# A change to a kernel

A Trainium2 kernel in Tile for eight cores. Each change is traced through the code before it is run; then its result is given, and at the end why.

## The inputs

From the reference program:

~~~python
D_MODEL = 1024
BATCH = 1
SEQ = 256
DEPTH = 1
RMS_EPS = 1e-6
NEG_INF = -1e30
SSD_EXPAND = 2
SSD_D_INNER = SSD_EXPAND * D_MODEL
SSD_HEAD_DIM = 64
SSD_N_HEADS = SSD_D_INNER // SSD_HEAD_DIM
SSD_N_GROUPS = 8
SSD_D_STATE = 128
SSD_CONV = 4
SSD_CHUNK = 128
SSD_GN = SSD_N_GROUPS * SSD_D_STATE
SSD_CONV_DIM = SSD_D_INNER + 2 * SSD_GN
ATT_HEAD_DIM = 64
ATT_N_HEADS = 16
ATT_WIDTH = ATT_N_HEADS * ATT_HEAD_DIM
MOBA_BLOCK = 256
MOBA_TOPK = 3
ATT_Q_BLOCK = 128
ROPE_THETA = 500000.0
ROT_DIM = ATT_HEAD_DIM // 4
FFN_HIDDEN = 2816
FFN_CONV = 3
IN_SIZES = (SSD_D_INNER, SSD_CONV_DIM, SSD_N_HEADS, ATT_WIDTH, ATT_WIDTH, ATT_WIDTH, 2 * D_MODEL)
IN_DIM = int(sum(IN_SIZES))
IN_OFFSETS = tuple(int(v) for v in np.cumsum(IN_SIZES)[:-1])
kernel_name = "hybrid_ssd_moba_convffn_block"
_drawn_inputs = setup_float32
def setup_float32(seed: int = 0) -> dict:
    key = jax.random.key(0)
    ks = jax.random.split(key, 20)
    f32 = jnp.float32
    def nrm(k, shape, scale):
        return jax.random.normal(k, shape, f32) * scale
    L = DEPTH
    dt0 = jnp.exp(jax.random.uniform(ks[5], (L, SSD_N_HEADS), f32, np.log(1e-3), np.log(1e-1)))
    return {
        "x": nrm(ks[0], (BATCH, SEQ, D_MODEL), 1.0),
        "norm1_w": 1.0 + nrm(ks[1], (L, D_MODEL), 0.02),
        "w_in": nrm(ks[2], (L, D_MODEL, IN_DIM), D_MODEL ** -0.5),
        "b_gate": nrm(ks[3], (L, 2 * D_MODEL), 0.01),
        "ssd_conv_w": nrm(ks[4], (L, SSD_CONV, SSD_CONV_DIM), SSD_CONV ** -0.5),
        "ssd_conv_b": nrm(ks[6], (L, SSD_CONV_DIM), 0.01),
        "ssd_dt_bias": dt0 + jnp.log(-jnp.expm1(-dt0)),
        "ssd_a_log": jnp.log(jax.random.uniform(ks[7], (L, SSD_N_HEADS), f32, 1.0, 16.0)),
        "ssd_d": 1.0 + nrm(ks[8], (L, SSD_N_HEADS), 0.01),
        "ssd_norm_w": 1.0 + nrm(ks[9], (L, SSD_D_INNER), 0.02),
        "w_ssd_proj": nrm(ks[10], (L, SSD_D_INNER, D_MODEL), SSD_D_INNER ** -0.5),
        "w_att_proj": nrm(ks[11], (L, ATT_WIDTH, D_MODEL), ATT_WIDTH ** -0.5),
        "w_out": nrm(ks[12], (L, D_MODEL, D_MODEL), D_MODEL ** -0.5),
        "norm2_w": 1.0 + nrm(ks[13], (L, D_MODEL), 0.02),
        "w_ffn_up": nrm(ks[14], (L, D_MODEL, 2 * FFN_HIDDEN), D_MODEL ** -0.5),
        "ffn_conv_w": nrm(ks[15], (L, FFN_CONV, FFN_HIDDEN), FFN_CONV ** -0.5),
        "ffn_conv_b": nrm(ks[16], (L, FFN_HIDDEN), 0.01),
        "w_ffn_down": nrm(ks[17], (L, FFN_HIDDEN, D_MODEL), FFN_HIDDEN ** -0.5),
        "norm_f_w": 1.0 + nrm(ks[18], (D_MODEL,), 0.02),
    }
def setup_float32(seed=0):
    import zlib
    import numpy as np
    out = dict(_drawn_inputs(seed))
    spreads = {}
    factors = {'norm1_w': 3.098,
     'b_gate': 8.0,
     'ssd_conv_b': 7.258,
     'ssd_d': 64.0,
     'ssd_norm_w': 5.329,
     'norm2_w': 3.991,
     'ffn_conv_b': 24.192,
     'norm_f_w': 8.43}
    for name, (base, spread) in spreads.items():
        noise = np.random.default_rng([zlib.crc32(name.encode()), seed]).standard_normal(out[name].shape)
        drawn = base * np.exp(spread * noise) if base else spread * noise
        out[name] = __import__('jax').numpy.asarray(drawn.astype(out[name].dtype))
    for name, factor in factors.items():
        out[name] = (out[name] * factor).astype(out[name].dtype)
    return out
def setup_inputs():
    return {k: jnp.asarray(v).astype(jnp.bfloat16) for k, v in setup_float32(0).items()}
~~~

## The kernel

This version passes the check below. Parts that the changes do not touch are left out, as marked.

~~~python
from contextlib import ExitStack
import numpy as np
import ml_dtypes
from concourse import mybir, bass
SH8 = ("core_a", "core_b", "hbm")
G = [list(range(8))]
A = mybir.AluOpType
F = mybir.ActivationFunctionType
BF = mybir.dt.bfloat16
F32 = mybir.dt.float32
EPS = 1e-6
def input_shard_spec():
    return {
        "ssd_norm_w": (None, SH8),
        "ssd_a_log": (None, SH8),
        "ssd_d": (None, SH8),
        "ssd_dt_bias": (None, SH8),
        "w_ssd_proj": (None, None, SH8),
        "w_att_proj": (None, None, SH8),
        "w_out": (None, None, SH8),
        "ffn_conv_w": (None, None, SH8),
        "ffn_conv_b": (None, SH8),
        "w_ffn_down": (None, SH8, None),
    }
def _consts():
    i = np.arange(128)
    ident = (i[:, None] == i[None, :]).astype(np.float32)
    tri = (i[:, None] <= i[None, :]).astype(np.float32)
    strict = (i[:, None] > i[None, :]).astype(np.float32)
    ones = np.ones((128, 128), np.float32)
    neg = np.where(i[None, :] > i[:, None], -1e30, 0.0).astype(np.float32)
    perm = np.zeros((128, 128), np.float32)
    for h in range(2):
        for d in range(8):
            perm[h * 64 + d + 8, h * 64 + d] = -1.0
            perm[h * 64 + d, h * 64 + d + 8] = 1.0
    blk = (i[:64, None] // 4 == i[None, :64] // 4).astype(np.float32)
    fold = (3 + 4 * (i[:, None] % 16) == np.arange(67)[None, :]).astype(np.float32)
    inv = np.float32(500000.0) ** (-np.arange(0, 16, 2, dtype=np.float32) / np.float32(16))
    ang = np.arange(256, dtype=np.float32)[None, :] * inv[:, None]
    cos = np.ones((128, 256), np.float32)
    sin = np.zeros((128, 256), np.float32)
    for h in range(2):
        for half in range(2):
            cos[h * 64 + half * 8:h * 64 + half * 8 + 8] = np.cos(ang)
            sin[h * 64 + half * 8:h * 64 + half * 8 + 8] = np.sin(ang)
    rest = np.concatenate([tri, ones, tri, strict, neg, perm, cos, sin], axis=1)
    return ident.astype(ml_dtypes.bfloat16), rest.astype(ml_dtypes.bfloat16), blk, fold.astype(ml_dtypes.bfloat16)
def kernel(tc, ins, outs):
    nc = tc.nc
    V, S, PL, PE, SP = nc.vector, nc.scalar, nc.gpsimd, nc.tensor, nc.sync
# ... lines 52 to 56 left out
    with tc.sbuf_pool(name="sb", bufs=1) as sb, tc.psum_pool(name="ps", bufs=4) as pp:
        def T(shape, dtype, name):
            return sb.tile(shape, dtype, name=name)
        def bank(shape, dtype, name):
            nb[0] += 1
            tag = "b0" if nb[0] % 2 or nb[1] else "b1"
            return pp.tile(shape, dtype, name=name, tag=tag)
        nb = [0, 0]
        mm = PE.matmul
        att_all = [T([128, 8, 128], BF, f"att_all{t}") for t in range(2)]
        ssd_all = [T([128, 8, 256], BF, f"ssd_all{t}") for t in range(2)]
        mrg_all = [T([128, 8, 128], BF, f"mrg_all{t}") for t in range(2)]
        x1_all = T([128, 8, 256], BF, "x1_all")
        ss_all = T([128, 8, 2], F32, "ss_all")
        red = [T([128, 1024], BF, f"red{t}") for t in range(2)]
        fin = [T([64, 8, 256], BF, f"fin{t}") for t in range(2)]
        with tc.collective(
            replica_groups=G,
            shared_outs=[att_all[0][:], att_all[1][:], ssd_all[0][:], ssd_all[1][:], mrg_all[0][:], mrg_all[1][:], x1_all[:], ss_all[:], red[0][:], red[1][:], fin[0][:], fin[1][:]],
            sems=14,
        ) as cc, ExitStack() as es:
            def gather(dst, src, i, pat="R (q k) f -> S (R q) k f"):
                inc = cc.remote_dma_broadcast_einops(dst, src, remote_sem=cc.sems[i], repeat=pat, sizes={"k": 8} if "k" in pat else None)
                cc.wait_inc(cc.sems[i], inc, acquire=[dst])
            def row_diag(r, name):
                dg = T([128, 2, 2, 128], BF, "dg_" + name)
                rh = T([128, 2], BF, "rh_" + name)
                rl = T([128, 2], F32, "rl_" + name)
                V.tensor_copy(rh[:], r[:])
                for t in range(2):
                    V.tensor_scalar(dg[:, 0, t, :], ident[:], r[:, t:t + 1], None, A.mult)
                V.tensor_tensor(rl[:], r[:], rh[:], A.subtract)
                for t in range(2):
                    V.tensor_scalar(dg[:, 1, t, :], ident[:], rl[:, t:t + 1], None, A.mult)
                return dg
            def row_bcast(dg, name):
                ps = bank([128, 256], F32, "rs_" + name)
                for i in range(2):
                    mm(ps[:], lhsT=ones_b[:], rhs=dg[:, i, :, :], start=(i == 0), stop=(i == 1))
                return ps
            def warm(n):
                wb = bank([128, 512], F32, "warm")
                for _ in range(n):
                    mm(wb[:], lhsT=wsrc[:, 0:128], rhs=wsrc[:], start=True, stop=True)
            def bc2(ap, n=2):
                return ap.unsqueeze(1).to_broadcast([ap.shape[0], n, ap.shape[1]])
# ... lines 103 to 141 left out
            def wload(name, off, n):
                t = T([128, 8, n], BF, "w_" + name)
                SP.dma_start(out=t[:], in_=w_in[:, bass.ds(pid * n + off, n)].rearrange("(k p) c -> p k c", p=128))
                return t
# ... lines 146 to 163 left out
            w_gs = wload("gs", 9248, 128)
            w_ga = wload("ga", 10272, 128)
            w_ssd = T([128, 2, 8, 128], BF, "w_ssd")
            ssw = ins["w_ssd_proj"]
            for i in range(2):
                SP.dma_start(out=w_ssd[:, i, :, :].rearrange("p k c -> p (k c)"),
                             in_=bass.AP(tensor=ssw.tensor if hasattr(ssw, "tensor") else ssw, offset=i * 16384, ap=[[32768, 8], [1024, 16], [1, 1024]]))
            w_att = T([128, 8, 128], BF, "w_att")
            SP.dma_start(out=w_att[:], in_=ins["w_att_proj"][0].rearrange("(p k) c -> p k c", k=8))
            w_oc = T([128, 8, 128], BF, "w_oc")
            x_sl = T([128, 2, 128], BF, "x_sl")
            w_ua = T([128, 8, 352], BF, "w_ua")
            w_ug = T([128, 8, 352], BF, "w_ug")
            w_dn = T([128, 3, 1024], BF, "w_dn")
            fold = T([128, 67], BF, "fold")
            blk = T([64, 64], F32, "blk")
            nfw = T([64, 256], BF, "nfw")
            SP.dma_start(out=x_sl[:], in_=xin[:, bass.ds(pid * 128, 128)].rearrange("(t p) c -> p t c", p=128))
            def load_ua(k):
                SP.dma_start(out=w_ua[:, k:k + 4, :], in_=up[k * 128:k * 128 + 512, bass.ds(pid * 352, 352)].rearrange("(k p) c -> p k c", p=128))
            def load_ug(k):
                SP.dma_start(out=w_ug[:, k:k + 4, :], in_=up[k * 128:k * 128 + 512, bass.ds(pid * 352 + 2816, 352)].rearrange("(k p) c -> p k c", p=128))
            load_ua(0)
            SP.dma_start(out=w_oc[:], in_=ins["w_out"][0].rearrange("(p k) c -> p k c", k=8))
            def late_loads0():
                V.tensor_copy(w_ua[0:1, 4, 0:2], ya[0:1, 0:2])
                load_ua(4)
            def late_loads1():
                V.tensor_copy(w_ug[0:1, 0, 0:2], mg[0:1, 0:2])
                load_ug(0)
            def late_loads2():
                V.tensor_copy(w_ug[0:1, 4, 0:2], sss[0:1, :])
                load_ug(4)
                SP.dma_start(out=w_dn[:, 0:2, :], in_=dn[0:256, :].rearrange("(k p) c -> p k c", p=128))
                SP.dma_start(out=w_dn[0:96, 2, :], in_=dn[256:352, :])
                SP.dma_start(out=blk[:], in_=d_blk[:, :])
                SP.dma_start(out=fold[:], in_=d_fold[:, :])
                SP.dma_start(out=nfw[:], in_=bass.AP(tensor=nf.tensor, offset=nf.offset, ap=[[0, 16], [256, 4], [1, 256]]))
# ... lines 202 to 216 left out
            e_t = T([128, 4], F32, "e_t")
            V.memset(e_t[:], float(np.e))
            ones_b = T([128, 128], BF, "ones_b")
            V.memset(ones_b[:], 1.0)
            cin = T([128, 4, 260], BF, "cin")
            V.memset(cin[:, :, 0:4], 0.0)
            abuf = T([128, 3, 258], BF, "abuf")
            V.memset(abuf[:, :, 0:2], 0.0)
            sel = T([128, 1024], BF, "sel")
            PL.memset(sel[:], 0.0)
            negw = T([128, 384], BF, "negw")
            V.memset(negw[:, 0:128], 0.0)
            warm(7)
            ss1 = T([128, 2], F32, "ss1")
            junk0 = T([128, 1024], BF, "junk0")
# ... lines 232 to 235 left out
            for t in range(2):
                if t == 1:
                    PE.transpose(vp[:], vec1[:], ident[0:8, 0:8])
                for k in range(8):
                    PE.transpose(tps[k // 2][:, k % 2, t * 128:t * 128 + 128], x[:, t, k * 128:k * 128 + 128], ident[:])
            V.scalar_tensor_tensor(junk1[:], x[:, 0, :], 1.0, x[:, 0, :], A.mult, A.mult, accum_out=ss1[:, 0:1])
            S.activation(junk0[:], x[:, 1, :], F.Square, accum_out=ss1[:, 1:2])
            n1w = T([128, 8], F32, "n1w")
# ... lines 244 to 260 left out
            KORD = (2, 0, 1, 3, 6, 4, 5, 7)
            def proj(dst, w, c0, n=128, part=(0, 8)):
                for i, k in list(enumerate(KORD))[part[0]:part[1]]:
                    mm(dst, lhsT=w[:, k, c0:c0 + n], rhs=xT[:, k, :], start=(i == 0), stop=(i == 7))
            def proj_tok(dst, w, ts=(0, 1)):
                for t in ts:
                    for k in range(8):
                        mm(dst[:, t, :], lhsT=xT[:, k, t * 128:t * 128 + 128], rhs=w[:, k, :], start=(k == 0), stop=(k == 7))
# ... lines 269 to 303 left out
            for i in range(2):
                V.tensor_tensor(zz[:, i, :], zps[i][:], rb[:], A.mult)
                S.activation(zs[:, i, :], zz[:, i, :], F.Silu)
            dA = T([128, 2, 4], F32, "dA")
            V.scalar_tensor_tensor(dA[:], dt[:], -1.0, ea[:].unsqueeze(1).to_broadcast([128, 2, 4]), A.mult, A.mult)
            cact = T([128, 4, 256], BF, "cact")
            def conv(j):
                cv = bank([128, 256], F32, "cv")
                for tap in range(4):
                    mm(cv[:], lhsT=diag[:, j * 4 + tap, :], rhs=cin[:, j, 1 + tap:257 + tap], start=(tap == 0), stop=(tap == 3))
                S.activation(cact[:, j, :], cv[:], F.Silu, bias=vc[:, j, 4:5])
            for tap in range(4):
                PL.tensor_tensor(diag[:, 12 + tap, :], ident[:], vc[:, 3, tap:tap + 1].to_broadcast([128, 128]), A.mult)
            for b in range(1, 3):
                PL.tensor_copy(negw[:, b * 128:b * 128 + 128], neg)
            diagD = T([128, 2, 128], BF, "diagD")
            for t in range(2):
                PL.tensor_tensor(diagD[:, t, :], ident[:], dcol[:, t:t + 1].to_broadcast([128, 128]), A.mult)
            R0 = T([128, 4, 256], BF, "R0")
            R1 = T([128, 4, 128], BF, "R1")
            LA = T([128, 4, 256], BF, "LA")
            LB = T([128, 4, 128], BF, "LB")
            qk = T([128, 2, 256], BF, "qk")
            sAs = []
            def r01(h):
                V.tensor_scalar(R0[:, h, :], tri_ones, dA[:, 0, h:h + 1], None, A.mult)
                V.tensor_scalar(R1[:, h, :], tri, dA[:, 1, h:h + 1], None, A.mult)
            def seg(hh):
                sA = bank([128, 2, 256], F32, "sA")
                mm(sA[:], lhsT=strict, rhs=R0[:, hh * 2:hh * 2 + 2, :], start=True, stop=False)
                mm(sA[:, :, 128:256], lhsT=ones, rhs=R1[:, hh * 2:hh * 2 + 2, :], start=False, stop=True)
                sAs.append(sA)
# ... lines 336 to 363 left out
            MA = T([128, 4, 256], BF, "MA")
            MB = T([128, 4, 128], BF, "MB")
# ... lines 366 to 369 left out
            def evac_qk(i, src):
                V.tensor_tensor(qk[:, i, :], src, rb[:], A.mult)
                PL.tensor_tensor(t1[:, i, :], qk[:, i, :], cos, A.mult)
            def rot_mm(i):
                rps.append(bank([128, 256], F32, "rp"))
                mm(rps[i][:], lhsT=perm, rhs=qk[:, i, :], start=True, stop=True)
            def rot(i):
                V.tensor_tensor(t2[:, i, :], rps[i][:], sin, A.mult)
                V.tensor_tensor(qr[:, i, :], t1[:, i, :], t2[:, i, :], A.add)
# ... lines 379 to 401 left out
            def y_mm(t):
                yp = bank([128, 256], F32, "yp")
                yps.append(yp)
                mm(yp[:], lhsT=diagD[:, t, :], rhs=cact[:, t, :], start=True, stop=False, skip_group_check=True)
                for hh in range(2):
                    h = t * 2 + hh
                    mm(yp[hh * 64:hh * 64 + 64, :], lhsT=xdt[:, 0, h, :], rhs=MA[:, h, :], start=False, stop=False, skip_group_check=True)
                    mm(yp[hh * 64:hh * 64 + 64, 128:256], lhsT=xdt[:, 1, h, :], rhs=MB[:, h, :], start=False, stop=True, skip_group_check=True)
            y_mm(0)
            rot_mm(1)
            y_mm(1)
            scs = [bank([128, 384], F32, f"sc{h}") for h in range(2)]
            for h in range(2):
                mm(scs[h][:], lhsT=ident[:], rhs=negw[:], start=True, stop=False, skip_group_check=True)
            lvp = bank([128, 3, 6], BF, "lvp")
            for j in range(3):
                PE.transpose(lvp[:, j, :], lvec[:, j * 128:j * 128 + 128], ident[0:6, 0:6])
            vpj = bank([128, 2, 128], F32, "vpj")
            ssb = bank([128, 256], F32, "ssb")
            V.tensor_tensor(yz[:, 0, :], yps[0][:], zs[:, 0, :], A.mult)
            V.tensor_tensor(t2[:, 1, :], rps[1][:], sin, A.mult)
            V.tensor_tensor(yz[:, 1, :], yps[1][:], zs[:, 1, :], A.mult)
            for i in range(2):
                V.tensor_tensor(qr[:, i, :], t1[:, i, :], t2[:, i, :], A.add)
            for t in range(2):
                S.activation(sq[:, t, :], yz[:, t, :], F.Square)
            vl = T([128, 3, 6], F32, "vl")
            V.tensor_copy(vl[:], lvp[:])
            hv = T([128, 3, 2], F32, "hv")
            V.tensor_scalar(hv[:], vl[:, :, 4:6], 0.5, None, A.mult)
            nm = T([128, 4], F32, "nm")
            rs = T([128, 4], F32, "rs")
            ri = T([128, 4], F32, "ri")
            P = T([128, 2, 384], BF, "P")
            def score(h):
                hs = slice(h * 64, h * 64 + 64)
                mm(scs[h][:, 0:256], lhsT=qr[hs, 0, 128:256], rhs=qr[hs, 1, :], start=False, stop=True, skip_group_check=True)
                mm(scs[h][:, 256:384], lhsT=qr[hs, 0, 0:128], rhs=qr[hs, 1, 0:128], start=False, stop=True, skip_group_check=True)
            def vmm(t, k0, k1):
                for k in range(k0, k1):
                    mm(vpj[:, t, :], lhsT=xT[:, k, t * 128:t * 128 + 128], rhs=w_v[:, k, :], start=(k == 0), stop=(k == 7))
            vmm(0, 0, 4)
            mm(ssb[:], lhsT=ones, rhs=sq[:, 0, :], start=True, stop=False)
            score(0)
            mm(ssb[:], lhsT=ones, rhs=sq[:, 1, :], start=False, stop=True)
            vmm(0, 4, 8)
            score(1)
            vmm(1, 0, 8)
            lgs = T([128, 256], F32, "lgs")
            rgb = T([128, 256], BF, "rgb")
            S.activation(lgs[:], ssb[:], F.Ln, bias=epst[:], scale=1.0 / 256)
            S.activation(rgb[:], lgs[:], F.Exp, scale=-0.5)
            SPAN = ((256, 384), (0, 256))
            yn = T([128, 2, 256], BF, "yn")
            def negmax(h, t):
                lo, hi = SPAN[t]
                V.tensor_reduce(nm[:, h * 2 + t:h * 2 + t + 1], scs[h][:, lo:hi], mybir.AxisListType.X, A.max, negate=True)
            def expo(h, t):
                lo, hi = SPAN[t]
                S.activation(P[:, h, lo:hi], scs[h][:, lo:hi], F.Exp, bias=nm[:, h * 2 + t:h * 2 + t + 1], accum_out=rs[:, h * 2 + t:h * 2 + t + 1])
            def ynorm(t):
                V.tensor_tensor(yn[:, t, :], yw[:, t, :], rgb[:], A.mult)
                gather(ssd_all[t][:], yn[:, t, :], [1, 7][t])
            negmax(0, 0)
            negmax(0, 1)
            for t in range(2):
                V.tensor_scalar(yw[:, t, :], yz[:, t, :], vl[:, t, 5:6], None, A.mult)
            expo(0, 0)
            expo(0, 1)
            negmax(1, 1)
            expo(1, 1)
            ynorm(0)
            negmax(1, 0)
            expo(1, 0)
            ynorm(1)
            gtp = [bank([128, 256], F32, f"gtp{i}") for i in range(2)]
            PT = T([128, 2, 384], BF, "PT")
            avps = [bank([128, 128], F32, f"avp{t}") for t in range(2)]
            vv = T([128, 2, 128], BF, "vv")
            proj(gtp[0][:], w_gs, 0)
            proj(gtp[1][:], w_ga, 0, part=(0, 6))
            gg = T([128, 2, 256], F32, "gg")
            th = T([128, 2, 256], BF, "th")
            gt = T([128, 2, 256], BF, "gt")
            for h in range(2):
                if h == 0:
                    V.reciprocal(ri[:, 0:2], rs[:, 0:2])
                for t in ((0, 1) if h == 0 else (1, 0)):
                    lo, hi = SPAN[t]
                    u = h * 2 + t
                    if h == 1:
                        V.reciprocal(ri[:, u:u + 1], rs[:, u:u + 1])
                    V.tensor_scalar(P[:, h, lo:hi], P[:, h, lo:hi], ri[:, u:u + 1], None, A.mult)
                ptp = bank([128, 384], BF, "ptp")
                for b, c in enumerate((2, 0, 1)):
                    PE.transpose(ptp[:, b * 128:b * 128 + 128], P[:, h, c * 128:c * 128 + 128], ident[:])
                if h == 0:
                    for t in range(2):
                        S.activation(vv[:, t, :], vpj[:, t, :], F.Copy, scale=r1[:, t:t + 1])
                    S.copy(PT[:, h, :], ptp[:])
                    S.activation(dumo[:], dum[:], F.Silu)
                    proj(gtp[1][:], w_ga, 0, part=(6, 8))
                else:
                    V.tensor_tensor(gg[:, 0, :], gtp[0][:], rb[:], A.mult)
                    V.tensor_copy(PT[:, h, :], ptp[:])
                    V.tensor_tensor(gg[:, 1, :], gtp[1][:], rb[:], A.mult)
            psd = bank([128, 256], F32, "psd")
            def psd_mm(k0, k1):
                for k in range(k0, k1):
                    mm(psd[:], lhsT=w_ssd[:, k // 8, k % 8, :], rhs=ssd_all[k // 8][:, k % 8, :], start=(k == 0), stop=(k == 15))
            psd_mm(0, 2)
            ya = T([128, 256], BF, "ya")
            for t in range(2):
                for h in range(2):
                    hs = slice(h * 64, h * 64 + 64)
                    for b in range(t + 1):
                        mm(avps[t][hs, :], lhsT=vv[:, b, hs], rhs=PT[:, h, (t + b) * 128:(t + b) * 128 + 128], start=(b == 0), stop=(b == t), skip_group_check=True)
                ts = slice(t * 128, t * 128 + 128)
                V.tensor_copy(ya[:, ts], avps[t][:])
                gather(att_all[t][:], ya[:, ts], [0, 11][t])
            late_loads0()
            V.tensor_copy(sel[:, bass.ds(pid_v * 128, 128)], ident[:])
            for i in range(2):
                S.activation(th[:, i, :], gg[:, i, :], F.Tanh, bias=hv[:, i, 0:1], scale=0.5)
            V.tensor_scalar(gt[:], th[:], 0.5, 0.5, A.mult, A.add)
            psd_mm(2, 16)
            ms = T([128, 256], BF, "ms")
            V.tensor_tensor(ms[:], psd[:], gt[:, 0, :], A.mult)
            pas = [bank([128, 128], F32, f"pa{t}") for t in range(2)]
            ma = T([128, 256], BF, "ma")
            mg = T([128, 256], BF, "mg")
            for t in range(2):
                ts = slice(t * 128, t * 128 + 128)
                for k in range(8):
                    mm(pas[t][:], lhsT=w_att[:, k, :], rhs=att_all[t][:, k, :], start=(k == 0), stop=(k == 7))
# ... lines 537 to 545 left out
            dps = [[pp.tile([128, 512], F32, name=f"dp{t}{c}", tag="b1") for c in range(2)] for t in range(2)]
# ... lines 547 to 549 left out
            x1w = T([128, 256], BF, "x1w")
            sq2 = T([128, 256], BF, "sq2")
            x1b = T([128, 256], BF, "x1b")
            ssp = bank([128, 2], F32, "ssp")
            for t in range(2):
                ts = slice(t * 128, t * 128 + 128)
                for k in range(8):
                    mm(x1ps[t][:], lhsT=w_oc[:, k, :], rhs=mrg_all[t][:, k, :], start=False, stop=(k == 7))
                V.tensor_scalar(x1w[:, ts], x1ps[t][:], vl[:, 2, 4:5], None, A.mult)
                gather(x1_all[:, :, ts], x1w[:, ts], [3, 13][t], "R p f -> S p R f")
                S.activation(sq2[:, ts], x1ps[t][:], F.Square)
                S.copy(x1b[:, ts], x1ps[t][:])
            for t in range(2):
                if t == 1:
                    for u in range(2):
                        mm(ssp[:, u:u + 1], lhsT=sq2[:, u * 128:u * 128 + 128], rhs=ones[:, 0:1], start=True, stop=True)
                for c in range(2):
                    mm(dps[t][c][:], lhsT=x1b[:, t * 128:t * 128 + 128], rhs=sel[:, c * 512:c * 512 + 512], start=True, stop=False)
            sss = T([128, 2], F32, "sss")
            V.tensor_scalar(sss[:], ssp[:], 128 * EPS, None, A.add)
            late_loads2()
            gather(ss_all[:], sss[:], 4, "R p f -> S p R f")
            warm(1)
            ss2 = T([128, 2], F32, "ss2")
            V.tensor_reduce(ss2[:], ss_all[:].rearrange("p r t -> p t r"), mybir.AxisListType.X, A.add)
            r2 = T([128, 2], F32, "r2")
            r2h = T([128, 2], BF, "r2h")
            r2l = T([128, 2], F32, "r2l")
            dg2 = T([128, 2, 2, 128], BF, "dg2")
            PL.tensor_tensor(r2[:], ss2[:], mhalf[:], A.pow)
            PL.tensor_copy(r2h[:], r2[:])
            PL.tensor_tensor(r2l[:], r2[:], r2h[:], A.subtract)
            for i, r in enumerate((r2, r2l)):
                for t in range(2):
                    V.tensor_scalar(dg2[:, i, t, :], ident[:], r[:, t:t + 1], 32.0, A.mult, A.mult)
            sa = T([128, 3, 256], BF, "sa")
            cu = T([128, 2, 3, 256], BF, "cu")
            gn = T([128, 3, 256], BF, "gn")
            hid = T([128, 3, 256], BF, "hid")
            cps = [128, 128, 96]
            rb2 = T([128, 256], F32, "rb2")
            def up_mm(dst, w, j, k0=0, k1=8):
                n = cps[j]
                for k in range(k0, k1):
                    mm(dst[0:n, :], lhsT=w[:, k, j * 128:j * 128 + n], rhs=x1_all[:, k, :], start=(k == 0), stop=(k == 7))
            def taps01(j):
                n = cps[j]
                for tap in range(2):
                    S.activation(cu[0:n, tap, j, :], abuf[0:n, j, tap:tap + 256], F.Copy, scale=vl[0:n, j, tap:tap + 1])
            def tap2(j):
                n = cps[j]
                V.scalar_tensor_tensor(cu[0:n, 0, j, :], abuf[0:n, j, 2:258], vl[0:n, j, 2:3], cu[0:n, 0, j, :], A.mult, A.add)
            def add(j, nxt=()):
                n = cps[j]
                V.tensor_tensor(cu[0:n, 1, j, :], cu[0:n, 0, j, :], cu[0:n, 1, j, :], A.add)
                for i in nxt:
                    taps01(i)
                S.activation(sa[0:n, j, :], cu[0:n, 1, j, :], F.Silu, bias=vl[0:n, j, 3:4])
            def evac(j):
                n = cps[j]
                V.tensor_tensor(abuf[0:n, j, 2:258], aps[j][0:n, :], rb2[0:n, :], A.mult)
            gps = []
            def gate_mm(j):
                gps.append(bank([128, 256], F32, "gpf"))
                up_mm(gps[j], w_ug, j)
            def gate(j):
                n = cps[j]
                V.tensor_tensor(gn[0:n, j, :], gps[j][0:n, :], rb2[0:n, :], A.mult)
            def hidden(j):
                n = cps[j]
                V.tensor_tensor(hid[0:n, j, :], sa[0:n, j, :], gn[0:n, j, :], A.mult)
            def down(j, t, cs=(0, 1)):
                n = cps[j]
                for c in cs:
                    mm(dps[t][c][:], lhsT=hid[0:n, j, t * 128:t * 128 + 128], rhs=w_dn[0:n, j, c * 512:c * 512 + 512], start=False, stop=(j == 2))
            aps = []
            rbp2 = bank([128, 256], F32, "rs_n2")
            for j in range(3):
                aps.append(bank([128, 256], F32, "ap"))
            for t in range(2):
                ts = slice(t * 128, t * 128 + 128)
                for k in range(8):
                    mm(aps[0][:, ts], lhsT=w_ua[:, k, 0:128], rhs=x1_all[:, k, ts], start=(t == 0 and k == 0), stop=(k == 7), skip_group_check=True)
            up_mm(aps[1], w_ua, 1, 0, 6)
            for i in range(2):
                mm(rbp2[:], lhsT=ones_b[:], rhs=dg2[:, i, :, :], start=(i == 0), stop=(i == 1))
            up_mm(aps[1], w_ua, 1, 6, 8)
            up_mm(aps[2], w_ua, 2)
            V.tensor_copy(rb2[:], rbp2[:])
            gate_mm(0)
            gate_mm(1)
# ... lines 641 to 650 left out
            add(0)
            gate(0)
            tap2(1)
            add(1)
            S.activation(sa[0:96, 2, :], cv[:], F.Silu, bias=vl[0:96, 2, 3:4])
            hidden(0)
            gate(1)
            hidden(1)
            gate(2)
            hidden(2)
            S.preload_act_table_set("natural_log_exp_and_others")
            for j in range(3):
                down(j, 0)
            for c in range(2):
                for j in range(3):
                    down(j, 1, (c,))
            part = T([128, 2, 1024], BF, "part")
            def scatter(t, lo, hi, i):
                inc = cc.remote_dma_broadcast_einops(
                    red[t][:, lo:hi], part[:, t, lo:hi], remote_sem=cc.sems[i], rearrange="R (S q) f -> S (R q) f")
                cc.wait_inc(cc.sems[i], inc, acquire=[red[t][:, lo:hi]])
            for t in range(2):
                V.tensor_copy(part[:, t, 0:512], dps[t][0][:])
                if t == 1:
                    scatter(1, 0, 512, 8)
                S.copy(part[:, t, 512:1024], dps[t][1][:])
                if t == 1:
                    scatter(1, 512, 1024, 9)
                else:
                    scatter(0, 0, 1024, 5)
            fps = [bank([64, 256], F32, f"fp{t}") for t in range(2)]
            def fold_mm(t, c):
                mm(fps[t][:], lhsT=fold[:, 3 - c:67 - c], rhs=red[t][:, c * 256:c * 256 + 256], start=(c == 0), stop=(c == 3))
            s4 = T([64, 2], F32, "s4")
            fj = T([64, 2, 256], F32, "fj")
            q3 = T([64, 2], F32, "q3")
# ... lines 687 to 689 left out
            def sumsq(t):
                S.activation(fj[:, t, :], fps[t][:], F.Square, accum_out=s4[:, t:t + 1])
                bps.append(bank([64, 1], F32, "bp"))
                mm(bps[t][:], lhsT=blk[:], rhs=s4[:, t:t + 1], start=True, stop=True)
            def finish(t):
                S.activation(q3[:, t:t + 1], bps[t][:], F.Ln, bias=epst[0:64, :], scale=1.0 / 1024)
                S.activation(r3[:, t:t + 1], q3[:, t:t + 1], F.Exp, scale=-0.5)
                V.scalar_tensor_tensor(fo[:, t, :], fps[t][:], r3[:, t:t + 1], nfw[:], A.mult, A.mult)
                gather(fin[t][:], fo[:, t, :], [6, 10][t], "R p f -> S p R f")
            for c in range(4):
                fold_mm(0, c)
            for c in range(2):
                fold_mm(1, c)
# ... lines 703 to 708 left out
            for t in range(2):
                SP.dma_start(
                    out=bass.AP(tensor=outs[0].tensor if hasattr(outs[0], "tensor") else outs[0], offset=t * 131072, ap=[[256, 64], [16384, 8], [1, 256]]),
                    in_=fin[t][:])
~~~

## The check

Each version is built for the chip and then run in the instruction-level simulator with its race detector on. The run must end, and the outputs must be finite and agree with the reference within bounds. A version can fail by a data race, a semaphore race, a deadlock, NaN or inf, wrong values, a read of memory that it has not written, or a refusal by the build. The simulator fills memory that was never written with NaN and refuses most reads of bytes that still belong to an earlier tile. Tile gives a tile its slot at its first write; tiles of one tag take their slots in the order in which the code first writes them, while other ready work may be reordered; a deadlock over slots is found when the kernel is built.

## Change 1, to the kernel above

~~~diff
--- before.py
+++ after.py
@@ -45,6 +45,9 @@
             cos[h * 64 + half * 8:h * 64 + half * 8 + 8] = np.cos(ang)
             sin[h * 64 + half * 8:h * 64 + half * 8 + 8] = np.sin(ang)
     rest = np.concatenate([tri, ones, tri, strict, neg, perm, cos, sin], axis=1)
+    j = np.arange(64)
+    res = [((i[:, None] % 16 == j[None, :] // 4) & (i[:, None] // 16 == 2 * (j[None, :] % 4) + o)).astype(np.float32) for o in range(2)]
+    fold = np.concatenate([fold] + res, axis=1)
     return ident.astype(ml_dtypes.bfloat16), rest.astype(ml_dtypes.bfloat16), blk, fold.astype(ml_dtypes.bfloat16)
 def kernel(tc, ins, outs):
     nc = tc.nc
@@ -69,11 +72,12 @@
         x1_all = T([128, 8, 256], BF, "x1_all")
         ss_all = T([128, 8, 2], F32, "ss_all")
         red = [T([128, 1024], BF, f"red{t}") for t in range(2)]
+        res = T([128, 2, 128], BF, "res")
         fin = [T([64, 8, 256], BF, f"fin{t}") for t in range(2)]
         with tc.collective(
             replica_groups=G,
-            shared_outs=[att_all[0][:], att_all[1][:], ssd_all[0][:], ssd_all[1][:], mrg_all[0][:], mrg_all[1][:], x1_all[:], ss_all[:], red[0][:], red[1][:], fin[0][:], fin[1][:]],
-            sems=14,
+            shared_outs=[att_all[0][:], att_all[1][:], ssd_all[0][:], ssd_all[1][:], mrg_all[0][:], mrg_all[1][:], x1_all[:], ss_all[:], red[0][:], red[1][:], res[:], fin[0][:], fin[1][:]],
+            sems=15,
         ) as cc, ExitStack() as es:
             def gather(dst, src, i, pat="R (q k) f -> S (R q) k f"):
                 inc = cc.remote_dma_broadcast_einops(dst, src, remote_sem=cc.sems[i], repeat=pat, sizes={"k": 8} if "k" in pat else None)
@@ -175,7 +179,7 @@
             w_ua = T([128, 8, 352], BF, "w_ua")
             w_ug = T([128, 8, 352], BF, "w_ug")
             w_dn = T([128, 3, 1024], BF, "w_dn")
-            fold = T([128, 67], BF, "fold")
+            fold = T([128, 195], BF, "fold")
             blk = T([64, 64], F32, "blk")
             nfw = T([64, 256], BF, "nfw")
             SP.dma_start(out=x_sl[:], in_=xin[:, bass.ds(pid * 128, 128)].rearrange("(t p) c -> p t c", p=128))
@@ -222,10 +226,8 @@
             V.memset(cin[:, :, 0:4], 0.0)
             abuf = T([128, 3, 258], BF, "abuf")
             V.memset(abuf[:, :, 0:2], 0.0)
-            sel = T([128, 1024], BF, "sel")
-            PL.memset(sel[:], 0.0)
-            negw = T([128, 384], BF, "negw")
-            V.memset(negw[:, 0:128], 0.0)
+            negw = T([128, 2, 2, 128], BF, "negw")
+            V.memset(negw[:, :, 0, :], 0.0)
             warm(7)
             ss1 = T([128, 2], F32, "ss1")
             junk0 = T([128, 1024], BF, "junk0")
@@ -314,8 +316,8 @@
                 S.activation(cact[:, j, :], cv[:], F.Silu, bias=vc[:, j, 4:5])
             for tap in range(4):
                 PL.tensor_tensor(diag[:, 12 + tap, :], ident[:], vc[:, 3, tap:tap + 1].to_broadcast([128, 128]), A.mult)
-            for b in range(1, 3):
-                PL.tensor_copy(negw[:, b * 128:b * 128 + 128], neg)
+            for b in range(2):
+                PL.tensor_copy(negw[:, b, 1, :], neg)
             diagD = T([128, 2, 128], BF, "diagD")
             for t in range(2):
                 PL.tensor_tensor(diagD[:, t, :], ident[:], dcol[:, t:t + 1].to_broadcast([128, 128]), A.mult)
@@ -410,9 +412,9 @@
             y_mm(0)
             rot_mm(1)
             y_mm(1)
-            scs = [bank([128, 384], F32, f"sc{h}") for h in range(2)]
-            for h in range(2):
-                mm(scs[h][:], lhsT=ident[:], rhs=negw[:], start=True, stop=False, skip_group_check=True)
+            scs = [bank([128, 2, 128 + 128 * t], F32, f"sc{t}") for t in range(2)]
+            mm(scs[0][:], lhsT=ident[:], rhs=negw[:, :, 1, :], start=True, stop=False, skip_group_check=True)
+            mm(scs[1][:], lhsT=ident[:], rhs=negw[:].rearrange("p a b c -> p a (b c)"), start=True, stop=False, skip_group_check=True)
             lvp = bank([128, 3, 6], BF, "lvp")
             for j in range(3):
                 PE.transpose(lvp[:, j, :], lvec[:, j * 128:j * 128 + 128], ident[0:6, 0:6])
@@ -432,95 +434,99 @@
             nm = T([128, 4], F32, "nm")
             rs = T([128, 4], F32, "rs")
             ri = T([128, 4], F32, "ri")
-            P = T([128, 2, 384], BF, "P")
-            def score(h):
-                hs = slice(h * 64, h * 64 + 64)
-                mm(scs[h][:, 0:256], lhsT=qr[hs, 0, 128:256], rhs=qr[hs, 1, :], start=False, stop=True, skip_group_check=True)
-                mm(scs[h][:, 256:384], lhsT=qr[hs, 0, 0:128], rhs=qr[hs, 1, 0:128], start=False, stop=True, skip_group_check=True)
+            P = [T([128, 2, 128 + 128 * t], BF, f"P{t}") for t in range(2)]
+            def score(t):
+                for h in range(2):
+                    hs = slice(h * 64, h * 64 + 64)
+                    mm(scs[t][:, h, :], lhsT=qr[hs, 0, t * 128:t * 128 + 128], rhs=qr[hs, 1, 0:128 + 128 * t], start=False, stop=True, skip_group_check=True)
             def vmm(t, k0, k1):
                 for k in range(k0, k1):
                     mm(vpj[:, t, :], lhsT=xT[:, k, t * 128:t * 128 + 128], rhs=w_v[:, k, :], start=(k == 0), stop=(k == 7))
             vmm(0, 0, 4)
             mm(ssb[:], lhsT=ones, rhs=sq[:, 0, :], start=True, stop=False)
+            mm(ssb[:], lhsT=ones, rhs=sq[:, 1, :], start=False, stop=True)
             score(0)
-            mm(ssb[:], lhsT=ones, rhs=sq[:, 1, :], start=False, stop=True)
+            score(1)
             vmm(0, 4, 8)
-            score(1)
             vmm(1, 0, 8)
             lgs = T([128, 256], F32, "lgs")
             rgb = T([128, 256], BF, "rgb")
             S.activation(lgs[:], ssb[:], F.Ln, bias=epst[:], scale=1.0 / 256)
             S.activation(rgb[:], lgs[:], F.Exp, scale=-0.5)
-            SPAN = ((256, 384), (0, 256))
             yn = T([128, 2, 256], BF, "yn")
-            def negmax(h, t):
-                lo, hi = SPAN[t]
-                V.tensor_reduce(nm[:, h * 2 + t:h * 2 + t + 1], scs[h][:, lo:hi], mybir.AxisListType.X, A.max, negate=True)
-            def expo(h, t):
-                lo, hi = SPAN[t]
-                S.activation(P[:, h, lo:hi], scs[h][:, lo:hi], F.Exp, bias=nm[:, h * 2 + t:h * 2 + t + 1], accum_out=rs[:, h * 2 + t:h * 2 + t + 1])
+            def expo(t, h):
+                S.activation(P[t][:, h, :], scs[t][:, h, :], F.Exp, bias=nm[:, t * 2 + h:t * 2 + h + 1], accum_out=rs[:, t * 2 + h:t * 2 + h + 1])
             def ynorm(t):
                 V.tensor_tensor(yn[:, t, :], yw[:, t, :], rgb[:], A.mult)
                 gather(ssd_all[t][:], yn[:, t, :], [1, 7][t])
-            negmax(0, 0)
-            negmax(0, 1)
             for t in range(2):
                 V.tensor_scalar(yw[:, t, :], yz[:, t, :], vl[:, t, 5:6], None, A.mult)
-            expo(0, 0)
-            expo(0, 1)
-            negmax(1, 1)
-            expo(1, 1)
+            V.tensor_reduce(nm[:, 0:2], scs[0][:], mybir.AxisListType.X, A.max, negate=True)
+            V.tensor_reduce(nm[:, 2:3], scs[1][:, 0, :], mybir.AxisListType.X, A.max, negate=True)
             ynorm(0)
-            negmax(1, 0)
-            expo(1, 0)
+            V.tensor_reduce(nm[:, 3:4], scs[1][:, 1, :], mybir.AxisListType.X, A.max, negate=True)
             ynorm(1)
+            for t in range(2):
+                for h in range(2):
+                    expo(t, h)
             gtp = [bank([128, 256], F32, f"gtp{i}") for i in range(2)]
-            PT = T([128, 2, 384], BF, "PT")
+            ptA = bank([128, 2, 128], BF, "ptA")
+            ptB = [bank([128, 2, 128], BF, f"ptB{h}") for h in range(2)]
             avps = [bank([128, 128], F32, f"avp{t}") for t in range(2)]
+            psd = bank([128, 256], F32, "psd")
+            PTA = T([128, 2, 128], BF, "PTA")
+            PTB = T([128, 2, 2, 128], BF, "PTB")
             vv = T([128, 2, 128], BF, "vv")
-            proj(gtp[0][:], w_gs, 0)
-            proj(gtp[1][:], w_ga, 0, part=(0, 6))
             gg = T([128, 2, 256], F32, "gg")
             th = T([128, 2, 256], BF, "th")
             gt = T([128, 2, 256], BF, "gt")
-            for h in range(2):
-                if h == 0:
-                    V.reciprocal(ri[:, 0:2], rs[:, 0:2])
-                for t in ((0, 1) if h == 0 else (1, 0)):
-                    lo, hi = SPAN[t]
-                    u = h * 2 + t
-                    if h == 1:
-                        V.reciprocal(ri[:, u:u + 1], rs[:, u:u + 1])
-                    V.tensor_scalar(P[:, h, lo:hi], P[:, h, lo:hi], ri[:, u:u + 1], None, A.mult)
-                ptp = bank([128, 384], BF, "ptp")
-                for b, c in enumerate((2, 0, 1)):
-                    PE.transpose(ptp[:, b * 128:b * 128 + 128], P[:, h, c * 128:c * 128 + 128], ident[:])
-                if h == 0:
-                    for t in range(2):
-                        S.activation(vv[:, t, :], vpj[:, t, :], F.Copy, scale=r1[:, t:t + 1])
-                    S.copy(PT[:, h, :], ptp[:])
-                    S.activation(dumo[:], dum[:], F.Silu)
-                    proj(gtp[1][:], w_ga, 0, part=(6, 8))
-                else:
-                    V.tensor_tensor(gg[:, 0, :], gtp[0][:], rb[:], A.mult)
-                    V.tensor_copy(PT[:, h, :], ptp[:])
-                    V.tensor_tensor(gg[:, 1, :], gtp[1][:], rb[:], A.mult)
-            psd = bank([128, 256], F32, "psd")
+            ya = T([128, 256], BF, "ya")
             def psd_mm(k0, k1):
                 for k in range(k0, k1):
                     mm(psd[:], lhsT=w_ssd[:, k // 8, k % 8, :], rhs=ssd_all[k // 8][:, k % 8, :], start=(k == 0), stop=(k == 15))
+            def pnorm(t, h):
+                u = t * 2 + h
+                V.tensor_scalar(P[t][:, h, :], P[t][:, h, :], ri[:, u:u + 1], None, A.mult)
+            def ptB_mm(h):
+                for b in range(2):
+                    PE.transpose(ptB[h][:, b, :], P[1][:, h, b * 128:b * 128 + 128], ident[:])
+            def avout(t):
+                V.tensor_copy(ya[:, t * 128:t * 128 + 128], avps[t][:])
+                gather(att_all[t][:], ya[:, t * 128:t * 128 + 128], [0, 11][t])
+            V.reciprocal(ri[:, 0:2], rs[:, 0:2])
+            pnorm(0, 0)
+            pnorm(0, 1)
+            V.reciprocal(ri[:, 2:3], rs[:, 2:3])
+            for t in range(2):
+                S.activation(vv[:, t, :], vpj[:, t, :], F.Copy, scale=r1[:, t:t + 1])
+            proj(gtp[0][:], w_gs, 0)
+            proj(gtp[1][:], w_ga, 0, part=(0, 2))
+            for h in range(2):
+                PE.transpose(ptA[:, h, :], P[0][:, h, :], ident[:])
+            pnorm(1, 0)
+            V.tensor_copy(PTA[:], ptA[:])
+            proj(gtp[1][:], w_ga, 0, part=(2, 5))
+            ptB_mm(0)
+            S.copy(PTB[:, 0, :, :], ptB[0][:])
+            S.activation(dumo[:], dum[:], F.Silu)
+            V.reciprocal(ri[:, 3:4], rs[:, 3:4])
+            pnorm(1, 1)
+            for h in range(2):
+                hs = slice(h * 64, h * 64 + 64)
+                mm(avps[0][hs, :], lhsT=vv[:, 0, hs], rhs=PTA[:, h, :], start=True, stop=True, skip_group_check=True)
+            proj(gtp[1][:], w_ga, 0, part=(5, 8))
+            ptB_mm(1)
+            avout(0)
+            V.tensor_copy(PTB[:, 1, :, :], ptB[1][:])
             psd_mm(0, 2)
-            ya = T([128, 256], BF, "ya")
-            for t in range(2):
-                for h in range(2):
-                    hs = slice(h * 64, h * 64 + 64)
-                    for b in range(t + 1):
-                        mm(avps[t][hs, :], lhsT=vv[:, b, hs], rhs=PT[:, h, (t + b) * 128:(t + b) * 128 + 128], start=(b == 0), stop=(b == t), skip_group_check=True)
-                ts = slice(t * 128, t * 128 + 128)
-                V.tensor_copy(ya[:, ts], avps[t][:])
-                gather(att_all[t][:], ya[:, ts], [0, 11][t])
+            for h in range(2):
+                hs = slice(h * 64, h * 64 + 64)
+                for b in range(2):
+                    mm(avps[1][hs, :], lhsT=vv[:, b, hs], rhs=PTB[:, h, b, :], start=(b == 0), stop=(b == 1), skip_group_check=True)
+            V.tensor_tensor(gg[:, 0, :], gtp[0][:], rb[:], A.mult)
+            avout(1)
+            V.tensor_tensor(gg[:, 1, :], gtp[1][:], rb[:], A.mult)
             late_loads0()
-            V.tensor_copy(sel[:, bass.ds(pid_v * 128, 128)], ident[:])
             for i in range(2):
                 S.activation(th[:, i, :], gg[:, i, :], F.Tanh, bias=hv[:, i, 0:1], scale=0.5)
             V.tensor_scalar(gt[:], th[:], 0.5, 0.5, A.mult, A.add)
@@ -559,17 +565,17 @@
                 gather(x1_all[:, :, ts], x1w[:, ts], [3, 13][t], "R p f -> S p R f")
                 S.activation(sq2[:, ts], x1ps[t][:], F.Square)
                 S.copy(x1b[:, ts], x1ps[t][:])
-            for t in range(2):
-                if t == 1:
-                    for u in range(2):
-                        mm(ssp[:, u:u + 1], lhsT=sq2[:, u * 128:u * 128 + 128], rhs=ones[:, 0:1], start=True, stop=True)
-                for c in range(2):
-                    mm(dps[t][c][:], lhsT=x1b[:, t * 128:t * 128 + 128], rhs=sel[:, c * 512:c * 512 + 512], start=True, stop=False)
+            xtp = bank([128, 2, 128], BF, "xtp")
+            xr = T([128, 2, 128], BF, "xr")
+            PE.transpose(xtp[:, 0, :], x1b[:, 0:128], ident[:])
+            for u in range(2):
+                mm(ssp[:, u:u + 1], lhsT=sq2[:, u * 128:u * 128 + 128], rhs=ones[:, 0:1], start=True, stop=True)
+            PE.transpose(xtp[:, 1, :], x1b[:, 128:256], ident[:])
+            S.copy(xr[:], xtp[:])
             sss = T([128, 2], F32, "sss")
             V.tensor_scalar(sss[:], ssp[:], 128 * EPS, None, A.add)
             late_loads2()
             gather(ss_all[:], sss[:], 4, "R p f -> S p R f")
-            warm(1)
             ss2 = T([128, 2], F32, "ss2")
             V.tensor_reduce(ss2[:], ss_all[:].rearrange("p r t -> p t r"), mybir.AxisListType.X, A.add)
             r2 = T([128, 2], F32, "r2")
@@ -579,6 +585,8 @@
             PL.tensor_tensor(r2[:], ss2[:], mhalf[:], A.pow)
             PL.tensor_copy(r2h[:], r2[:])
             PL.tensor_tensor(r2l[:], r2[:], r2h[:], A.subtract)
+            inc = cc.remote_dma_broadcast_einops(res[:], xr[:], remote_sem=cc.sems[14], rearrange="R (S q) t f -> S (R q) t f")
+            cc.wait_inc(cc.sems[14], inc, acquire=[res[:]])
             for i, r in enumerate((r2, r2l)):
                 for t in range(2):
                     V.tensor_scalar(dg2[:, i, t, :], ident[:], r[:, t:t + 1], 32.0, A.mult, A.mult)
@@ -621,19 +629,22 @@
             def down(j, t, cs=(0, 1)):
                 n = cps[j]
                 for c in cs:
-                    mm(dps[t][c][:], lhsT=hid[0:n, j, t * 128:t * 128 + 128], rhs=w_dn[0:n, j, c * 512:c * 512 + 512], start=False, stop=(j == 2))
+                    mm(dps[t][c][:], lhsT=hid[0:n, j, t * 128:t * 128 + 128], rhs=w_dn[0:n, j, c * 512:c * 512 + 512], start=(j == 0), stop=(j == 2))
             aps = []
             rbp2 = bank([128, 256], F32, "rs_n2")
             for j in range(3):
                 aps.append(bank([128, 256], F32, "ap"))
-            for t in range(2):
+            def up_half(j, t, k0=0, k1=8):
                 ts = slice(t * 128, t * 128 + 128)
-                for k in range(8):
-                    mm(aps[0][:, ts], lhsT=w_ua[:, k, 0:128], rhs=x1_all[:, k, ts], start=(t == 0 and k == 0), stop=(k == 7), skip_group_check=True)
-            up_mm(aps[1], w_ua, 1, 0, 6)
+                for k in range(k0, k1):
+                    mm(aps[j][:, ts], lhsT=w_ua[:, k, j * 128:j * 128 + 128], rhs=x1_all[:, k, ts], start=(t == 0 and k == 0), stop=(k == 7), skip_group_check=True)
+            up_half(0, 0)
+            up_half(1, 0)
+            up_half(0, 1)
+            up_half(1, 1, 0, 4)
             for i in range(2):
                 mm(rbp2[:], lhsT=ones_b[:], rhs=dg2[:, i, :, :], start=(i == 0), stop=(i == 1))
-            up_mm(aps[1], w_ua, 1, 6, 8)
+            up_half(1, 1, 4, 8)
             up_mm(aps[2], w_ua, 2)
             V.tensor_copy(rb2[:], rbp2[:])
             gate_mm(0)
@@ -680,7 +691,7 @@
                     scatter(0, 0, 1024, 5)
             fps = [bank([64, 256], F32, f"fp{t}") for t in range(2)]
             def fold_mm(t, c):
-                mm(fps[t][:], lhsT=fold[:, 3 - c:67 - c], rhs=red[t][:, c * 256:c * 256 + 256], start=(c == 0), stop=(c == 3))
+                mm(fps[t][:], lhsT=fold[:, 3 - c:67 - c], rhs=red[t][:, c * 256:c * 256 + 256], start=False, stop=(c == 3), skip_group_check=True)
             s4 = T([64, 2], F32, "s4")
             fj = T([64, 2, 256], F32, "fj")
             q3 = T([64, 2], F32, "q3")
@@ -696,6 +707,9 @@
                 S.activation(r3[:, t:t + 1], q3[:, t:t + 1], F.Exp, scale=-0.5)
                 V.scalar_tensor_tensor(fo[:, t, :], fps[t][:], r3[:, t:t + 1], nfw[:], A.mult, A.mult)
                 gather(fin[t][:], fo[:, t, :], [6, 10][t], "R p f -> S p R f")
+            for t in range(2):
+                for o in range(2):
+                    mm(fps[t][:, o * 128:o * 128 + 128], lhsT=fold[:, 67 + o * 64:131 + o * 64], rhs=res[:, t, :], start=True, stop=False, skip_group_check=True)
             for c in range(4):
                 fold_mm(0, c)
             for c in range(2):
~~~

### Trace

1. The hunks, in order.
   - `_consts`: `fold` grows from 67 to 67+64+64 = 195 columns.
   - New shared tile `res` [128,2,128] BF; `sems` 14 to 15; the SBUF `fold` tile becomes [128,195].
   - `sel` goes; `negw` becomes [128,2,2,128], with its writers re-indexed.
   - `scs` is split by token half t instead of by head; so are `P`, `score`, the reduces and `expo`.
   - `ptp` (two banks) becomes `ptA`, `ptB[0..1]`; `PT` becomes `PTA`, `PTB`; `psd` is declared earlier.
   - The `sel` matmuls into `dps` go; `xtp` (bank) and `xr` (SBUF) come; `warm(1)` goes.
   - A new remote send of `xr` to `res` uses `cc.sems[14]`.
   - `down` starts `dps` at j == 0; `up_half` reorders the up projection.
   - `fold_mm` loses its start flag; four matmuls per core seed `fps` first.

2. Constants. Row i of `res` is R*16+q. The residual selector sets column j when q == j//4 and R == 2*(j%4)+o. `fold[:, 3-c:67-c]` sends row i to output row 4q+c, which carries channels c*256 to c*256+255. For j = 4q+c, R = 2c+o covers channels c*256+o*128 onward, which is exactly columns o*128 of `fps`. The slices 67:131 and 131:195 end at 195. The DRAM constant behind `d_fold` is in the left-out lines. The index arithmetic is right.

3. `negw`. Block 0 of each head comes from `V.memset(negw[:, :, 0, :], 0.0)`, block 1 from `PL.tensor_copy(negw[:, b, 1, :], neg)` for b = 0, 1. `scs[0]` takes block 1 only (the diagonal mask), and `scs[1]` takes [0, neg] per head. All bytes have a writer. `scs[1]` is 2*256*4 = 2048 bytes, exactly one bank.

4. `score`. For t = 0, h = 0 uses `qr[0:64]` and h = 1 uses `qr[64:128]`; both write `scs[0]`. Formerly each head had its own bank. Can the two collide? The operands lie in different row tiles (rows 0–63 and 64–127), and the outputs share one bank on all quadrants at disjoint columns. The Trainium skill's PSUM page says that different row tiles cannot access one bank at the same time, and that TensorE writes from different row tiles into one bank × quadrant raised the collision error. Nothing but queue order separates the two matmuls; for t = 1 it is the same with 256 columns. This is a real hazard on the chip. Whether it appears depends on overlap within TensorE; whether the race detector models that is not shown. It stays open as a possible B.

5. Softmax operands. `V.tensor_reduce(nm[:, 0:2], scs[0][:], X)` maps [128,2,128] to two columns. `nm[:, 2:3]` and `nm[:, 3:4]` cover t = 1. `expo(t, h)` reads column t*2+h and writes `rs` at that column. The reciprocals cover 0:2, 2:3 and 3:4 before `pnorm` reads them. Every column is written first.

6. Attention product. `ptA[:, h]` holds P[0] transposed, `ptB[h][:, b]` holds key block b for t = 1. `avps[0]` uses `vv[:, 0]` with start and stop both true; `avps[1]` sums b = 0, 1. Heads write partitions 0–63 and 64–127, so each `start=True` clears other quadrants only. The last `PTB[:, 1]` copy precedes the `avps[1]` matmuls. Sound.

7. Slots. From `scs0`, the tags alternate: one tag gets scs0, lvp, ssb, gtp1, ptB0, avps0, psd; the other gets scs1, vpj, gtp0, ptA, ptB1, avps1, with four slots each. `ptB0`, `avps0` and `psd` need the three slots of `lvp`, freed by the `vl` copy, `ssb`, freed by `lgs`, and `scs0`, freed by `expo(0, *)`. On the other tag `ptB1` waits for `expo(1, *)` and `avps1` for the `vv` copies. None of these releases depends on the waiting tile. The `nb[1]` switch and `x1ps` are in left-out lines. `dps` takes the b1 slots from `down(0, 0)` on instead of from before the up projection, so they are held for less time. No cycle is visible.

8. `dps`. With the `sel` seed gone, `start=(j == 0)` clears each bank once. t = 0 runs j = 0, 1, 2 for both c; t = 1 runs them per c. Each `dps[t][c]` fills one bank alone, so no other group shares it. Fine.

9. `xr` and `res`. `xtp` holds two BF transposes of 128 even, contiguous columns; nothing accumulates there. `S.copy(xr[:], xtp[:])` precedes the send. Semaphore 14 is the fifteenth of 15 and has this sole visible use. The wait acquires `res[:]` before the seed matmuls. Both tensors are per-partition [2,128]; 128 rows split as 8*16. This closes.

10. `up_half`. For `aps[0]` and `aps[1]`, start is true only at t == 0, k == 0. At t = 1 the bits of columns 128–255 are clear, so k = 0 overwrites and k = 1 to 7 add. `aps[1]` resumes with k = 4 to 7 after `rbp2`, which is another bank. Correct.

11. The `fps` seed:
   `mm(fps[t][:, o * 128:o * 128 + 128], lhsT=fold[...], rhs=res[:, t, :], start=True, stop=False, skip_group_check=True)`.
   Do both halves survive until `fold_mm`? `fps[t]` is [64,256] F32, 1024 bytes in one bank, partitions 0–63.
   - o = 0: start clears the bank's bits on two quadrants, writes columns 0–127 and sets their bits.
   - o = 1: start clears the bits of the whole 2 KiB bank on the same quadrants, columns 0–127 included, then sets only 128–255.
   - `fold_mm(t, 0)`, with `start=False`, writes all 256 columns. Columns 128–255 have the bit set and add. Columns 0–127 have it clear and are overwritten.
   - c = 1, 2, 3 add to both.
   The Trainium skill's PSUM page states this rule: a start clears bits over the whole bank in the written quadrants, and a later accumulate onto clear bits overwrites. The data written by o = 0 is lost, and no error is raised.

12. Does anything restore it? The old residual path through `sel` and `dps` is deleted, so `part` now carries only the FFN result. Columns 0–127 of each 256-column group, half of all channels, lose x1. `S.activation(fj..., F.Square, accum_out=s4)` then sums a wrong square, so the final scale is wrong for the other half too. If o = 0 and o = 1 swapped, the other half would be lost instead. x1 includes the unit-variance input, so the loss is far beyond rounding; every value stays finite.

13. Weighing. The row-tile overlap of step 4 comes earlier in the kernel, but it depends on timing and on what the detector models. The loss in step 11 occurs on every schedule, follows from the written bits the simulator keeps, and `skip_group_check=True` suggests the group check is off there. No build refusal, unwritten read or deadlock was found in the printed lines. The forecast is finite but wrong outputs, with a bank conflict in `scs` as the lesser possibility.

Verdict before the run: it gives wrong values (chance of passing: 4 in 100).

### Result

The version failed with a data race.

~~~text
concourse.bass_interp.WorkerRaceCondition: Worker process crashed during simulation: 1 (exit code 1), 2 (exit code 1), 3 (exit code 1), 4 (exit code 1), 5 (exit code 1), 6 (exit code 1), 7 (exit code 1), 8 (exit code 1)
Worker 1 raised bass_rust.PsumBankConflict: PSUM bank conflict (core 0): PE WRITE(sc0_507) and the earlier PE WRITE(sc0_507) both use PSUM bank 3, partitions 0-31, and nothing orders them: the earlier instruction is PE instruction #322 and engine PE is only synchronized with PE instructions through #298. PSUM collision: two Tensor Engine matmuls from different row tiles (stationary operands at SBUF partitions 0 and 64, tiling mode 64x128) write the same PSUM bank quadrant (partitions 0-127 and 0-127) without ordering. The PE array runs different row tiles of one tiling mode concurrently; on tr [cut]
Prior Instruction I-539 :  PE Matmult wait:S[DVE_88]>=60 out=[dt.float32@sc0_507_set:[[256, 128], [1, 128]]] in=[dt.bfloat16@qr_456_set+256:[[512, 64], [1, 128]], dt.bfloat16@qr_456_set:[[512, 64], [1, 128]]] start_tensor_calc=False stop_tensor_calc=True tile_size=(64, 128) tile_position=(0, 0) ldweights=False  layer=timed_kernel
Current Instruction I-540 :  PE Matmult out=[dt.float32@sc0_507_set+128:[[256, 128], [1, 128]]] in=[dt.bfloat16@qr_456_set+33024:[[512, 64], [1, 128]], dt.bfloat16@qr_456_set+32768:[[512, 64], [1, 128]]] start_tensor_calc=False stop_tensor_calc=True tile_size=(64, 128) tile_position=(64, 0) ldweights=False  update:S[PE_88]+=2 layer=timed_kernel
Prior Instruction Traceback:
File "kernel.py", line 448, in kernel
score(0)
File "kernel.py", line 441, in score
mm(scs[t][:, h, :], lhsT=qr[hs, 0, t * 128:t * 128 + 128], rhs=qr[hs, 1, 0:128 + 128 * t], start=False, stop=True, skip_group_check=True)
~~~

## Trying a fix

Step 4 found this fault: instructions I-539 and I-540 are the two heads of `score(0)`, tile positions (0, 0) and (64, 0), both writing `sc0_507` in bank 3. Operands spanning all rows remove the row tiles. Step 11's `fps` start flag is mended too.

~~~diff
--- before.py
+++ after.py
@@ -436,8 +436,11 @@
             ri = T([128, 4], F32, "ri")
             P = [T([128, 2, 128 + 128 * t], BF, f"P{t}") for t in range(2)]
+            qpad = T([128, 2, 256], BF, "qpad")
+            for h in range(2):
+                V.memset(qpad[64 - h * 64:128 - h * 64, h, :], 0.0)
+                V.tensor_copy(qpad[h * 64:h * 64 + 64, h, :], qr[h * 64:h * 64 + 64, 0, :])
             def score(t):
                 for h in range(2):
-                    hs = slice(h * 64, h * 64 + 64)
-                    mm(scs[t][:, h, :], lhsT=qr[hs, 0, t * 128:t * 128 + 128], rhs=qr[hs, 1, 0:128 + 128 * t], start=False, stop=True, skip_group_check=True)
+                    mm(scs[t][:, h, :], lhsT=qpad[:, h, t * 128:t * 128 + 128], rhs=qr[:, 1, 0:128 + 128 * t], start=False, stop=True, skip_group_check=True)
             def vmm(t, k0, k1):
                 for k in range(k0, k1):
@@ -710,5 +713,5 @@
             for t in range(2):
                 for o in range(2):
-                    mm(fps[t][:, o * 128:o * 128 + 128], lhsT=fold[:, 67 + o * 64:131 + o * 64], rhs=res[:, t, :], start=True, stop=False, skip_group_check=True)
+                    mm(fps[t][:, o * 128:o * 128 + 128], lhsT=fold[:, 67 + o * 64:131 + o * 64], rhs=res[:, t, :], start=(o == 0), stop=False, skip_group_check=True)
             for c in range(4):
                 fold_mm(0, c)
~~~

Each score matmul now reads all 128 rows; zeros in the other head's half of `qpad` add nothing, so the values stay and no row tiles remain. In `fps`, o = 1 finds its bits clear and overwrites, while o = 0 keeps its bits. `qpad` costs 1024 bytes per partition against the 2048 that `sel` gave up. The left-out slot and tag lines are the main remaining risk. Chance of passing: 82 in 100.

The patched version passed the check.

The pass confirms that full-row operands end the conflict while both heads still share one bank per token half; the patched version was not run on a chip. It cures the fault without a wait between the two matmuls, and gives up running the two heads' score matmuls on separate row tiles at once. The `fps` flag was not tested alone, so the run does not prove that hunk by itself. A bank for each head in `scs` would also keep the two row tiles apart.

## Why change 1 failed

The deciding rule, from the Trainium skill's PSUM page, is that different row tiles of one tiling mode must not write one bank × quadrant unordered, disjoint columns included. Before the change `scs[h]` gave each head its own bank, so both score writes into a bank came from one row tile. A chip would be harmed: that page measured error 1004 from four fp32 columns per matmul, and here there are at least 128.

The trace in hindsight. Step 4 found the exact pair and rule, then left it open: "Whether it appears depends on overlap within TensorE; whether the race detector models that is not shown." Step 13 kept that as "it depends on timing" and ranked it below the `fps` loss. The check names a race detector, and the two `score` matmuls have only queue order between them on every schedule. They stand far ahead of `fps`, so this fault is met first.

Steps 11 and 12 hold by the PSUM page's zero-region rule. That second fault was never run by itself, since the simulator stopped earlier and the patched version mends both. Its `start=(o == 0)` lets the second seed land on clear bits without another clear.

To carry over. When a regrouping puts matmuls of one tiling mode whose stationary operands start at different partitions (0 and 64 here) into the same quadrant of one PSUM bank, with only queue order between them, treat it as a race even at disjoint columns: TensorE queue order does not separate row tiles of one tiling mode.
